# A change to a kernel

A Trainium2 kernel in raw Bass. Each change is traced through the code before it is run; then its result is given, and at the end why.

## The inputs

From the reference program:

~~~python
D_MODEL = 1024
BATCH = 1
SEQ = 512
DEPTH = 1
CHUNK = 64
Q_BLOCK = 128
MIX_WIDTH = D_MODEL
POOL_WIDTH = MIX_WIDTH // 2
POOL_WINDOWS = (2, 4, 8, 16)
POOL_GROUPS = len(POOL_WINDOWS)
POOL_GROUP_DIM = POOL_WIDTH // POOL_GROUPS
ATTN_WIDTH = MIX_WIDTH - POOL_WIDTH
DIFF_HEAD_DIM = 64
V_HEAD_DIM = 2 * DIFF_HEAD_DIM
N_DIFF_HEADS = ATTN_WIDTH // V_HEAD_DIM
IN_WIDTH = POOL_WIDTH + 3 * ATTN_WIDTH
D_FF = 2816
CONV_WIDTH = 3
ROPE_THETA = 10000.0
EPS = 1e-6
PLE_DIM = 256
ATT_HEADS = 8
ATT_HEAD_DIM = 64
KV_LATENT = 128
IDX_HEADS = 8
IDX_HEAD_DIM = 64
TOPK_MAX = 256
ATT_SCALE = ATT_HEAD_DIM ** -0.5
IDX_W_SCALE = (IDX_HEADS ** -0.5) * (IDX_HEAD_DIM ** -0.5)
REL_BUCKETS = 32
REL_MAX_DIST = 128
HG_HEADS = 4
HG_KEY_DIM = 128
HG_VAL_DIM = 128
ATT_WIDTH = ATT_HEADS * ATT_HEAD_DIM
IDX_Q_WIDTH = IDX_HEADS * IDX_HEAD_DIM
HG_KW = HG_HEADS * HG_KEY_DIM
HG_VW = HG_HEADS * HG_VAL_DIM
N_IN = sum(IN_SPLITS)
_drawn_inputs = setup_inputs
def setup_inputs(seed=0):
    out = dict(first_inputs(seed))
    for name, value in second_inputs(seed + 1).items():
        if name != "x":
            out[name + "_2"] = value
    return out
def setup_inputs(seed=0):
    import zlib
    import numpy as np
    out = dict(_drawn_inputs(seed))
    spreads = {}
    factors = {'lambda_k2': 6.949,
     'conv_b': 2.762,
     'rel_bias_2': 4.572,
     'kv_norm_g_2': 3.614,
     'kidx_norm_g_2': 3.128,
     'b_gate_2': 8.0,
     'ffn2_pre_g_2': 2.889,
     'ffn2_post_g_2': 4.305,
     'ple_pre_g_2': 18.262,
     'hgrn_lb_2': 3.087,
     'hgrn_norm_g_2': 4.877,
     'ple_post_g_2': 3.143}
    for name, (base, spread) in spreads.items():
        noise = np.random.default_rng([zlib.crc32(name.encode()), seed]).standard_normal(out[name].shape)
        drawn = base * np.exp(spread * noise) if base else spread * noise
        out[name] = __import__('jax').numpy.asarray(drawn.astype(out[name].dtype))
    for name, factor in factors.items():
        out[name] = (out[name] * factor).astype(out[name].dtype)
    return out
~~~

## The kernel

This version passes the check below. Parts that the changes do not touch are left out, as marked.

~~~python
from contextlib import ExitStack
import numpy as np
import concourse.bass as bass
from concourse import mybir
F32 = mybir.dt.float32
F32R = mybir.dt.float32r
I32 = mybir.dt.int32
ALU = mybir.AluOpType
ACT = mybir.ActivationFunctionType
AX_X = mybir.AxisListType.X
P = 128
T = 512
D = 1024
DC = D // P
FF = 2816
FC = FF // P
# ... lines 17 to 30 left out
DOWN_CHUNKS = FC // 2
SLOT = DOWN_CHUNKS * P
SLOTS = 4
# ... lines 34 to 36 left out
PARAMS = {}
_at = 0
for _name, _n in (("norm_mix_g", 8), ("norm_ffn_g", 8), ("norm_final_g", 8), ("pool_scale", 4),
# ... lines 40 to 44 left out
    PARAMS[_name] = (_at, _n)
# ... lines 46 to 53 left out
STAGES = (("proj1", 16, DC), ("wo", DC, DC), ("up1", 2 * FC, DC), ("down1", 2 * DC, DOWN_CHUNKS),
          ("up2", 2 * FC, DC), ("down2", 2 * DC, DOWN_CHUNKS), ("proj2", len(TILES2), DC),
          ("branch", 2 * DC, 4), ("out", DC, DC),
          ("up3", 2 * FC, DC), ("down3", 2 * DC, DOWN_CHUNKS), ("pproj", 2, DC), ("ple", DC, DC))
UNIT = {}
_at = 0
for _name, _n, _c in STAGES:
    UNIT[_name] = (_at, _n, _c)
# ... lines 62 to 68 stand in the diff
    for rate in rates:
        pieces, left = [], min(rate, end - at)
        while left:
            n = min(left, DC - at % DC)
            pieces.append((at // DC, at % DC, at % DC + n))
            at, left = at + n, left - n
        steps.append(pieces)
    assert at == end, (at, end)
    return steps
def closed(pieces):
    return [t for t, _, end in pieces if end == DC]
# ... lines 80 to 88 left out
TILE = {}
_uses = [0] * BANKS
def _tile(name, i, bank_):
    TILE[name, i] = (bank_, _uses[bank_])
    _uses[bank_] += 1
def _tiles(name, first, end, over=BANKS, start=0):
    for i in range(first, end):
        _tile(name, i, start + i % over)
_tiles("proj1", 0, 16, 3)
_tiles("attn", 0, HEADS, 1, 3)
_tiles("wo", 0, DC)
_tiles("up1", 0, 2 * FC)
_tiles("down1", 0, DC)
_tiles("up2", 0, 2 * FC)
_tiles("down2", 0, DC)
_tiles("proj2", 0, TILES2.index("gate0"))
_tiles("proj2", TILES2.index("gate0"), len(TILES2), 2)
_tiles("olat", 0, DSA_HEADS, 2, 2)
_tiles("hgrn", 0, HEADS, 2, 2)
_tiles("branch", 0, 2 * DC)
_tiles("out", 0, DC)
_tiles("up3", 0, 2 * FC)
_tiles("down3", 0, DC)
_tiles("pproj", 0, DC)
_tiles("ple", 0, DC)
# ... lines 114 to 170 left out
SQUARE = {n: 8 * i for i, n in enumerate(
# ... lines 172 to 214 left out
def two_blocks(nc, ins, spill, bias_rows, out):
    with ExitStack() as ctx:
# ... lines 217 to 220 left out
        def placer(start, end):
            at = [start]
            def put(name, shape, dtype=F32):
                size = (int(np.prod(shape[1:])) * 4 + 31) // 32 * 32
# ... lines 225 to 232 left out
        raw = keep("raw", [P, SLOTS, SLOT])
        w_lo = placer(raw_at, keep.at[0])("w_lo", [P, SLOTS, SLOT], F32R)
        w_hi = keep("w_hi", [P, SLOTS, SLOT], F32R)
# ... lines 236 to 240 left out
        h_hi = keep("h_hi", [P, FC, T], F32R)
        h_lo = keep("h_lo", [P, FC, T], F32R)
# ... lines 243 to 246 left out
        sum_sq = keep("sum_sq", [P, T])
        sq = keep("sq", [P, 2, T])
# ... lines 249 to 255 left out
        val = keep("val", [P, T])
# ... lines 257 to 344 left out
        def tile_bank(stage, i):
            return bank[TILE[stage, i][0]]
        def aux_bank(*name):
            return bank[BANKS + AUX[name] % AUX_BANKS]
        def tile_sem(stage, i):
            return bank_free[TILE[stage, i][0]]
        def tile_read(stage, i):
            return tile_sem(stage, i), TILE[stage, i][1] + 1
        def tile_done(stage, i):
            per_tile = 2 if stage.startswith("down") else 1
            return unit_done, UNIT[stage][0] + per_tile * (i + 1)
# ... lines 356 to 364 left out
        unit_high = sem("unit_high")
        unit_split = sem("unit_split")
        unit_done = sem("unit_done")
# ... lines 368 to 377 left out
        sq_ready = sem("sq_ready")
        sum_added = sem("sum_added")
        head_sq = sem("head_sq")
        chunk_ready = sem("chunk_ready")
# ... lines 382 to 403 left out
        high_done = sem("high_done")
        silu_ready = sem("silu_ready")
        gate_ready = sem("gate_ready")
        hidden_ready = sem("hidden_ready")
# ... lines 408 to 435 left out
        def _(sp):
            def load_unit(src, u, slot, size):
                sp.dma_start(raw[:, slot, 0:size], src).then_inc(raw_loaded[slot], 16)
            def load_stage(name):
                first, n, blocks = UNIT[name]
                src = ins["w_" + name]
                size = blocks * P
# ... lines 443 to 446 left out
                if loops:
                    with sp.Fori(0, loops) as it:
                        for j in range(SLOTS):
                            u = first + straight + j
                            sp.wait_ge(unit_done, u - SLOTS + 1 + it * SLOTS)
                            unit = src[bass.ds(it * SLOTS + (straight + j), 1), :, :]
                            load_unit(unit.rearrange("u p m -> (u p) m"), u, u % SLOTS, size)
                for i in range(straight + loops * SLOTS, n):
                    u = first + i
                    sp.wait_ge(unit_done, u - SLOTS + 1)
# ... lines 457 to 465 left out
            for name, n, _ in STAGES:
# ... lines 467 to 472 left out
        def _(pool):
            def split_unit(u, size, it=0, per_loop=0):
                slot, half = u % SLOTS, u % SLOTS
# ... lines 476 to 491 stand in the diff
                if loops > 1:
                    with pool.Fori(0, loops) as it:
                        for j in range(SLOTS):
                            split_unit(first + start + j, size, it, SLOTS)
                    start += SLOTS * loops
                for i in range(start, end):
                    split_unit(first + i, size)
            def split_for(t):
                u = UNIT["proj2"][0] + t + 3
                split_unit(u, BLOCKS_OF[u] * P)
            def make_diff(e):
# ... lines 503 to 508 left out
                src = run[:, h % 2, max(0, l - 6), :].rearrange("p (n c) -> p n c", c=2 * b)
                to = diff[:, e % 2, :].rearrange("p (n c) -> p n c", c=2 * b)
                mid = src[:, :, b - 1:b].broadcast_to([P, T // (2 * b), b])
                ins_ = pool.tensor_tensor(to[:, :, 0:b], mid, src[:, :, 0:b], ALU.subtract)
# ... lines 513 to 525 stand in the diff
            for a in range(DSA_STEPS + 4):
                if a < DSA_STEPS:
                    h, i = a // QB, a % QB
                    end, first_col = (i + 1) * P, (QB - 1 - i) * P
# ... lines 530 to 536 left out
                    pool.tensor_tensor(bias_mask[a % 2][:, 0:end], t_bias[:, h % 2, first_col:first_col + end],
                                       score[i][:, :], ALU.add).then_inc(bias_mask_ready, 1)
                if a >= 3:
                    for t in closed(FILL2[a - 3]):
                        split_for(t)
            make_diff(0)
# ... lines 543 to 555 stand in the diff
            def wait(pair):
                pe.wait_ge(pair[0], pair[1])
            def wait_bank(stage, i, turn=0):
                number, former = TILE[stage, i]
                if former:
                    pe.wait_ge(bank_free[number], former + turn)
            def unit_blocks(u, n, dst, chunk_at, hi, lo, first, last, it=0, per_loop=0, ready=None,
                            units=1):
                half = u % SLOTS
                pe.wait_ge(unit_split, u + 1 + it * per_loop)
                for c in range(n):
# ... lines 567 to 569 left out
                    wh, wl = w_hi[:, half, c * P:(c + 1) * P], w_lo[:, half, c * P:(c + 1) * P]
# ... lines 571 to 573 left out
                if units:
                    step.then_inc(unit_done, units)
            def project(stage, i, ready=None, hi=a_hi, lo=a_lo):
                first, _, blocks = UNIT[stage]
                wait_bank(stage, i)
                unit_blocks(first + i, blocks, tile_bank(stage, i), 0, hi, lo, True, True, ready=ready)
            def fill(stage, pieces):
                for t, c0, c1 in pieces:
                    u, dst = UNIT[stage][0] + t, tile_bank(stage, t)
                    if c0 == 0:
                        wait_bank(stage, t)
                        pe.wait_ge(unit_split, u + 1)
# ... lines 586 to 591 left out
                    if c1 == DC:
                        step.then_inc(unit_done, 1)
# ... lines 594 to 606 left out
            def sum_x(name):
                pe.wait_ge(sum_added, SQUARE[name] + DC)
                stat_bank_free(name)
                sum_columns(sum_sq).then_inc(total_ready, 1)
            def sum_head(group, h):
# ... lines 612 to 614 left out
                sum_columns(sq[:, h % 2, :], QB * h).then_inc(total_ready if h == HEADS - 1 else head_summed, 1)
# ... lines 616 to 657 left out
            def down(stage, turn):
# ... lines 659 to 670 left out
                wait(tile_read("proj1", t))
# ... lines 672 to 748 left out
                    first_tiles("proj2", "mixpre")
# ... lines 750 to 760 left out
                        wait(tile_read("proj2", 2))
# ... lines 762 to 773 left out
                        wait(tile_read("proj2", 7 + m // 2))
# ... lines 775 to 779 left out
                        wait(tile_read("proj2", 11 + m))
# ... lines 781 to 788 left out
                        wait(tile_read("proj2", 3 + h // 2))
# ... lines 790 to 878 left out
            for i, units in [(0, 1), (2, 0), (1, 1), (3, 2)] + [(i, 1) for i in range(4, 2 * DC)]:
                first = UNIT["branch"][0]
                wait_bank("branch", i)
                chunks = 4 * (i % 2)
                unit_blocks(first + i, 4, tile_bank("branch", i), chunks, a_hi, a_lo, True, True,
                            ready=(act_ready, SPLIT["y"] + chunks) if i < 2 else None, units=units)
# ... lines 885 to 894 left out
            for i in range(DC):
                dst, u = tile_bank("pproj", i), UNIT["pproj"][0] + i // 4
                wait_bank("pproj", i)
                pe.wait_ge(unit_split, u + 1)
# ... lines 899 to 906 left out
                step.then_inc(unit_done if i % 4 == 3 else head_ready, 1)
            total_x("post2")
            first_tiles("ple", "plepre")
# ... lines 910 to 913 left out
        def _(act):
            fn = nc.scalar.activation
            def wait(pair):
                act.wait_ge(pair[0], pair[1])
            def unit_high_part(u, it=0, per_loop=0):
                if u >= LAST_UNIT:
                    return
                slot, size = u % SLOTS, BLOCKS_OF[u] * P
                act.wait_ge(raw_loaded[slot], 16 * (u // SLOTS + 1) + it * (16 * per_loop // SLOTS))
                fn(w_hi[:, slot, 0:size], raw[:, slot, 0:size], ACT.Copy).then_inc(unit_high, 1)
            def units_done(v, it=0, per_loop=0):
                act.wait_ge(unit_done, v + it * per_loop)
                if v + 2 not in EARLY:
                    unit_high_part(v + 2, it, per_loop)
            def tile_finished(stage, i):
# ... lines 929 to 934 stand in the diff
                if q >= 2:
                    act.wait_ge(sum_added, q - 1)
                fn(sq[:, q % 2, :], src, ACT.Square).then_inc(sq_ready, 1)
# ... lines 938 to 941 left out
            def square_head(group, h, src):
                if h >= 2:
                    act.wait_ge(head_summed, h - 1 + (3 if group == "hgrn" else 0))
                fn(sq[:, h % 2, :], src[:, h, :], ACT.Square).then_inc(head_sq, 1)
            def high(c, dst):
                act.wait_ge(chunk_ready, c + 1)
                fn(dst, chunk[:, c % 2, :], ACT.Copy).then_inc(hi_ready, 1)
# ... lines 949 to 959 stand in the diff
            def highs(stage, first=0, n=DC, dst=a_hi):
                for k in range(first, first + n):
# ... lines 962 to 968 stand in the diff
                              (onehot[:, :], "c_onehot"), (rel[:, :], "rel")):
                src = ins[name].rearrange("p (g c) -> p g c", g=4) if name == "c_count" else ins[name]
                act.dma_start(dst, src).then_inc(const1_loaded, 16)
# ... lines 972 to 978 left out
            for k in range(DC):
                if k in START_UNITS:
                    unit_high_part(START_UNITS.index(k))
# ... lines 982 to 990 left out
            def keep_tile1(t):
                tile_finished("proj1", t)
# ... lines 993 to 998 left out
                fn(unrot[:, r % 2, :], tile_bank("proj1", t)[:, :], ACT.Copy).then_inc(tile_sem("proj1", t), 1)
# ... lines 1000 to 1007 left out
            for a in range(ATT_STEPS + 2):
# ... lines 1009 to 1026 left out
                if 1 <= a <= ATT_STEPS:
                    act.wait_ge(aux_ready, AUX["turn", a - 1] + 1)
                    n = ((a - 1) % QB + 1) * P
                    fn(attn_t[:, (a - 1) % 2, 0:n], aux_bank("turn", a - 1)[:, 0:n], ACT.Copy).then_inc(
                        aux_sem("turn", a - 1), 1)
# ... lines 1032 to 1043 left out
                if a >= 2 and (a - 2) % QB == QB - 1:
                    h = (a - 2) // QB
                    act.wait_ge(head_ready, h + 1)
                    fn(o1[:, h, :], tile_bank("attn", h)[:, :], ACT.Copy).then_inc(tile_sem("attn", h), 1)
                    wait(tile_read("attn", h))
                    if h == 0:
                        act.wait_ge(sum_added, DC)
                    square_head("head", h, o1)
                if a == ATT_STEPS:
                    highs("mix1", 0, 4)
            unit_high_part(UNIT["wo"][0] + 3)
# ... lines 1055 to 1061 stand in the diff
                scaled_high("norm_ffn_g", k)
            take_root("norm2", D)
            def silu_pairs(i, it=0, per_loop=0):
                first = UNIT["up1"][0]
                for j in (i, i + 1):
                    units_done(first + 2 * j + 1, it, 2 * per_loop)
                    units_done(first + 2 * j + 2, it, 2 * per_loop)
                    act.wait_ge(gate_ready, j + 1 + it * per_loop)
                    fn(silu[:, :], gate[:, :], ACT.Silu).then_inc(silu_ready, 1)
            silu_pairs(0)
            with act.Fori(0, FC // 2 - 2) as it:
# ... lines 1073 to 1079 stand in the diff
            def silus(stage, turn):
                first = UNIT[stage][0]
                slots = [gate, silu]
                def one(i, it=0, per_loop=0):
                    if i:
                        units_done(first + 2 * i + 1, it, 2 * per_loop)
                    act.wait_ge(tile_sem(stage, 2 * i), TILE[stage, 2 * i][1] + 1 + it * (2 * per_loop // BANKS))
                    fn(slots[i % 2][:, :], slots[i % 2][:, :], ACT.Silu).then_inc(silu_ready, 1)
                    if i:
                        units_done(first + 2 * i + 2, it, 2 * per_loop)
                one(0)
                one(1)
                with act.Fori(0, FC // 2 - 2) as it:
                    one(2, it, 2)
                    one(3, it, 2)
                one(FC - 2)
# ... lines 1096 to 1114 left out
            def keep_gate(n):
                s = SPILLED["gate"] + n - TILES2.index("gate0")
                tile_finished("proj2", n)
                act.wait_ge(spill_out[s % 2], 16 * (s // 2))
                fn(spill_slot[s % 2][:, :], tile_bank("proj2", n)[:, :], ACT.Copy).then_inc(tile_sem("proj2", n), 1)
                wait(tile_read("proj2", n))
                act.dma_start(spill[s], spill_slot[s % 2][:, :]).then_inc(spill_out[s % 2], 16)
            for n, name in enumerate(TILES2[:LEAD2]):
# ... lines 1123 to 1127 left out
                    tile_finished("proj2", n)
                if kind in ("ckv", "kidx"):
                    wait(tile_read("proj2", n))
                    fn(sq[:, n, :], (ckv_raw, kidx_raw)[n][:, :], ACT.Square).then_inc(head_sq, 1)
                elif kind in SPILLED:
                    s = SPILLED[kind] + t
                    wait(tile_read("proj2", n))
# ... lines 1135 to 1265 left out
            def open_gates(m):
                act.wait_ge(gates_scaled, m + 1)
                for n in range(2):
                    slot = gates_in[:, 2 * (m % 2) + n, :]
# ... lines 1270 to 1272 left out
                tile_finished("branch", 2 * m)
                tile_finished("branch", 2 * m + 1)
# ... lines 1275 to 1288 left out
            for i in range(DC):
# ... lines 1290 to 1293 left out
                fn(p_proj[:, i, :], tile_bank("pproj", i)[:, :], ACT.Copy).then_inc(tile_sem("pproj", i), 1)
# ... lines 1295 to 1297 left out
            for i in range(DC + 1):
                if i < DC:
                    if i >= 2:
                        tile_finished("ple", i)
                    wait(tile_read("ple", i))
# ... lines 1303 to 1307 left out
        def _(dve):
            v = nc.vector
            steps = [0]
            def step(ins_, it=0, per_loop=0):
                steps[0] += 1
                ins_.then_inc(dve_step, 1)
                dve.wait_ge(dve_step, steps[0] + (it * per_loop if per_loop else 0))
            def wait(pair):
                dve.wait_ge(pair[0], pair[1])
# ... lines 1317 to 1329 left out
            def norm_heads(group, src, g, before):
                invert(group, HEADS * QB)
                make_diagonal()
                for h in range(HEADS):
# ... lines 1334 to 1340 left out
                    if h:
                        dve.wait_ge(chunk_ready, c)
                    v.scalar_tensor_tensor(chunk[:, c % 2, :], src[:, h, :], g(h), rstd[:, :], ALU.mult,
                                           ALU.mult).then_inc(chunk_ready, 1)
                    made(c)
                low(before + HEADS - 1, a_lo[:, 3 + HEADS, :], a_hi[:, 3 + HEADS, :])
            def rsqrt(name):
                invert(name)
                make_diagonal()
                take_rstd(name)
            def low(c, dst, hi):
                dve.wait_ge(hi_ready, c + 1)
                v.tensor_tensor(dst, chunk[:, c % 2, :], hi.bitcast(F32), ALU.subtract).then_inc(act_ready, 1)
            def made(c):
                dve.wait_ge(chunk_ready, c + 1)
# ... lines 1356 to 1367 stand in the diff
                c0 = SPLIT[stage]
                for k in range(DC + 1):
                    if k < DC:
                        slot_free(c0 + k)
                        v.scalar_tensor_tensor(chunk[:, (c0 + k) % 2, :], x[:, k, :], prm(g, k), rstd[:, :],
                                               ALU.mult, ALU.mult).then_inc(chunk_ready, 1)
# ... lines 1374 to 1376 left out
            def add_square(stage, k):
                q = SQUARE[stage] + k
                dve.wait_ge(sq_ready, q + 1)
                if k == 0:
                    v.tensor_copy(sum_sq[:, :], sq[:, q % 2, :]).then_inc(sum_added, 1)
# ... lines 1382 to 1395 stand in the diff
                    if k < DC:
                        if last_read is not None:
                            wait(last_read(k))
# ... lines 1399 to 1401 left out
                                                    ALU.mult, ALU.mult))
                        v.tensor_tensor(x[:, k, :], x[:, k, :], chunk[:, k % 2, :], ALU.add).then_inc(signal, 1)
                    if k and square_stage:
# ... lines 1405 to 1410 stand in the diff
            v.memset(neg_row[:, 64:P], 0.0)
            step(v.memset(one_row[:, :], 1.0))
            dve.wait_ge(par_loaded, 16)
            for k in range(DC):
                scaled_low("norm1", "norm_mix_g", k)
                add_square("norm1", k)
            dve.sem_inc(chunk_ready, DC)
            for name, factor in (("attn_norm_g", 1.0 - LAM_INIT), ("ffn1_post_g", 0.5), ("ffn2_post_g", 0.5)):
                first, n = PARAMS[name]
# ... lines 1420 to 1425 left out
            step(v.tensor_scalar(turns[:, :], angle[:, :], float(1 / (2 * np.pi)), ROUND, ALU.mult, ALU.add))
# ... lines 1427 to 1431 left out
            v.tensor_scalar(cos[:, :], cos[:, :], -1.0, float(np.pi / 2), ALU.mult, ALU.add).then_inc(trig_in, 1)
            step(v.tensor_tensor(lam_in[:, 0:3:2, :], lam_in[:, 0:3:2, :], lam_in[:, 1:4:2, :], ALU.mult))
            v.tensor_reduce(small[:, 1:3], lam_in[:, 0:3:2, :], AX_X, ALU.add).then_inc(lam_sum, 1)
            lb = PARAMS["hgrn_lb0"][0]
            v.tensor_tensor(small[:, 32:36], par[:, lb:lb + 4], par[:, lb + 4:lb + 8], ALU.subtract).then_inc(
# ... lines 1437 to 1443 left out
            def take_tile1(t):
# ... lines 1445 to 1447 left out
                wait(tile_done("proj1", t))
# ... lines 1449 to 1454 left out
                v.tensor_tensor(dst, tile_bank("proj1", t)[:, :], rstd[:, :], ALU.mult).then_inc(
                    tile_sem("proj1", t), 1)
            def rotate(t):
                _, r = aux_of_tile1(t)
                raw_q = unrot[:, r % 2, :]
                dst = (q1, k1)[r % 2][:, r // 2, :]
                wait(tile_read("proj1", t))
# ... lines 1462 to 1468 left out
                v.tensor_tensor(dst, dst, rope_a[:, :], ALU.add).then_inc(rope_done, 1)
                dve.wait_ge(rope_done, r + 1)
            def pool_difference(t):
                g = TILES1[t][1]
                w = WINDOWS[g]
                wait(tile_read("proj1", t))
# ... lines 1475 to 1483 left out
                v.tensor_tensor(diff_[:, 0:w], rope_a[:, 0:w], token[:, 0:w], ALU.subtract).then_inc(pool_ready, 1)
# ... lines 1485 to 1491 left out
            for a in range(ATT_STEPS + 1):
# ... lines 1493 to 1501 left out
                if a:
# ... lines 1503 to 1506 left out
                    if b >= 2:
                        dve.wait_ge(aux_ready, AUX["turn", b - 2] + 1)
# ... lines 1509 to 1513 left out
                    v.scalar_tensor_tensor(attn[:, b % 2, 0:end], p0, small[:, 16 + s:17 + s], p1, ALU.mult,
                                           ALU.add).then_inc(attn_ready, 1)
# ... lines 1516 to 1526 left out
            for g in range(4):
# ... lines 1528 to 1530 left out
                step(v.tensor_scalar(chunk[:, c % 2, :], aux_bank("pool", g)[:, :], prm("pool_scale", g), None,
                                     ALU.mult))
                dve.sem_inc(aux_sem("pool", g), 1)
                dve.sem_inc(chunk_ready, 1)
                low(c, a_lo[:, g, :], a_hi[:, g, :])
            norm_heads("head", o1, lambda h: prm("attn_norm_g", h), SPLIT["mix1"] + 4)
# ... lines 1537 to 1544 stand in the diff
                dve.wait_ge(bias_out[n], 16 * (DSA_HEADS // 2))
# ... lines 1546 to 1563 stand in the diff
                                                    ALU.mult, ALU.add), it, per)
                        step(v.scalar_tensor_tensor(dst[:, 2:T], b[:, 0:T - 2], tap("conv_w0", i), dst[:, 2:T],
# ... lines 1566 to 1580 stand in the diff
                if k < DC:
                    v.scalar_tensor_tensor(x[:, k, :], x[:, k, :], prm("norm_final_g", k), rstd[:, :], ALU.mult,
# ... lines 1583 to 1618 stand in the diff
            def take_tile2(n):
                name = TILES2[n]
                kind, t = name.rstrip("0123456789"), int(name[len(name.rstrip("0123456789")):] or 0)
                wait(tile_done("proj2", n))
# ... lines 1623 to 1627 left out
                elif kind == "qa":
# ... lines 1629 to 1631 left out
                elif kind == "i":
# ... lines 1633 to 1638 left out
                v.tensor_tensor(dst, tile_bank("proj2", n)[:, :], rstd_mix[:, :], ALU.mult).then_inc(
                    tile_sem("proj2", n), 1)
            def norm_keys(name):
# ... lines 1642 to 1644 left out
                wait(tile_read("proj2", n))
# ... lines 1646 to 1655 left out
            def index_step(s):
# ... lines 1657 to 1662 left out
                else:
                    v.scalar_tensor_tensor(score[i][:, :], relu[:, s % 2, 0:w], widx[:, i, h:h + 1],
                                           score[i][:, :], ALU.mult, ALU.add).then_inc(relu_used, 1)
# ... lines 1666 to 1729 left out
            def make_keys(h):
# ... lines 1731 to 1734 left out
                v.tensor_scalar(hf[:, s, :], hf[:, s, :], small[:, 40 + h:41 + h], small[:, 36 + h:37 + h],
                                ALU.mult, ALU.add).then_inc(f_ready, 1)
                dve.wait_ge(f_ready, h + 1)
                v.tensor_scalar(hk[:, s, :], hf[:, s, :], -1.0, 1.0, ALU.mult, ALU.add).then_inc(k_ready, 1)
# ... lines 1739 to 1763 left out
            def split_for(t):
                u = UNIT["proj2"][0] + t + 3
                size = BLOCKS_OF[u] * P
                dve.wait_ge(unit_high, u + 1)
                dve.wait_ge(unit_split, u)
                v.tensor_tensor(w_lo[:, u % SLOTS, 0:size], raw[:, u % SLOTS, 0:size],
                                w_hi[:, u % SLOTS, 0:size].bitcast(F32), ALU.subtract).then_inc(unit_split, 1)
# ... lines 1771 to 1789 left out
                for t in closed(pieces):
                    split_for(t)
            for t in range(4):
# ... lines 1793 to 1798 stand in the diff
                for n in range(2):
                    slot = gates_in[:, 2 * (m % 2) + n, :]
                    scaled = v.tensor_tensor(slot, slot, rstd_mix[:, :], ALU.mult)
# ... lines 1802 to 1808 left out
            for m in range(DC):
                c = SPLIT["merged"] + m
                dve.wait_ge(gates_open, 2 * m + 2)
                for n in range(2):
                    wait(tile_done("branch", 2 * m + n))
                    v.tensor_tensor(gated[:, n, :], gates_in[:, 2 * (m % 2) + n, :],
                                    tile_bank("branch", 2 * m + n)[:, :], ALU.mult).then_inc(
                        tile_sem("branch", 2 * m + n), 1)
                    wait(tile_read("branch", 2 * m + n))
                slot_free(c)
                v.tensor_tensor(chunk[:, c % 2, :], gated[:, 0, :], gated[:, 1, :], ALU.add).then_inc(
                    chunk_ready, 1)
                if m + 1 < DC:
# ... lines 1822 to 1831 stand in the diff
                n = SPLIT["p"] + c
                slot_free(n)
                v.tensor_copy(chunk[:, n % 2, :], pe_in[:, c, :]).then_inc(chunk_ready, 1)
# ... lines 1835 to 1847 stand in the diff
                    dve.wait_ge(ple_open, k)
                    wait(tile_read("pproj", k - 1))
                    v.tensor_tensor(p_proj[:, k - 1, :], p_proj[:, k - 1, :], slots[(k - 1) % 2][:, :],
                                    ALU.mult).then_inc(y_ready, 1)
                    dve.wait_ge(y_ready, k)
                if k >= 2:
                    add_square("plepost", k - 2)
            add_square("plepost", DC - 1)
# ... lines 1856 to 1866 left out
def _layout(i):
    w2 = i["w_in_2"][0]
    at = {}
# ... lines 1870 to 1872 left out
        at[name] = pos
# ... lines 1874 to 1876 left out
        first = at[name] + P * int(tile[len(name):] or 0)
# ... lines 1878 to 1882 left out
    proj1 = np.concatenate([w1[:, first1[kind] + h * P:first1[kind] + (h + 1) * P] for kind, h in TILES1], axis=1)
    up1 = i["w_up"][0]
# ... lines 1885 to 1942 left out
~~~

## The check

Each version is built for the chip and then run in the instruction-level simulator with its race detector on. The run must end, and the outputs must be finite and agree with the reference within bounds. A version can fail by a data race, a semaphore race, a deadlock, NaN or inf, wrong values, a read of memory that it has not written, or a refusal by the build. The simulator fills memory that was never written with NaN and refuses most reads of bytes that still belong to an earlier tile. The race detector takes semaphore waits and drains, with what follows from them, as order. Queue order serves between TensorE's matmuls and transposes, except in the row-tile case below; on another engine it does not order a compute instruction's write after an earlier compute instruction's read, whatever the distance. It also counts as data races, when nothing orders them, two engines on one PSUM bank and 32-partition quadrant, reads included; two matmuls from different row tiles of one tiling mode into one bank and quadrant; and two Pool instructions in which different Q7 cores both read or both write the same 16 partitions, the cores being counted from each operand's start partition. A wait on an engine's compute instruction covers its earlier compute instructions. Most reads of SBUF or PSUM bytes last written under another tensor's name are refused, padding included.

## Change 1, to the kernel above

~~~diff
--- before.py
+++ after.py
@@ -62,7 +62,6 @@
     _at += _n
 START_UNITS = [0, 2, 4]
 EARLY = {UNIT[name][0] + 3 for name in ("proj1", "wo", "up1", "up2", "proj2", "branch", "out", "up3", "ple")}
-POOL_SUMS = {"up2": "pre1", "proj2": "mixpre", "up3": "pre2", "ple": "plepre"}
 BLOCKS_OF = [c for _, n, c in STAGES for _i in range(n)]
 def spread(first_tile, end_tile, rates):
     steps, at, end = [], first_tile * DC, end_tile * DC
@@ -476,16 +475,6 @@
                 hi, lo, src = w_hi[:, half, 0:size], w_lo[:, half, 0:size], raw[:, slot, 0:size]
                 pool.wait_ge(unit_high, u + 1 + it * per_loop)
                 pool.tensor_tensor(lo, src, hi.bitcast(F32), ALU.subtract).then_inc(unit_split, 1)
-            def add_squares(stage):
-                for k in range(1, DC):
-                    q = SQUARE[stage] + k
-                    pool.wait_ge(sq_ready, q + 1)
-                    if k == 1:
-                        pool.tensor_tensor(sum_sq[:, :], sq[:, 0, :], sq[:, 1, :], ALU.add).then_inc(sum_added, 2)
-                    else:
-                        pool.wait_ge(sum_added, q)
-                        pool.tensor_tensor(sum_sq[:, :], sum_sq[:, :], sq[:, q % 2, :], ALU.add).then_inc(
-                            sum_added, 1)
             def split_units(name, start, end):
                 first, size = UNIT[name][0], UNIT[name][2] * P
                 loops = max(0, end - start) // SLOTS
@@ -513,13 +502,9 @@
                 if b <= 32:
                     ins_ = pool.tensor_tensor(to[:, :, b:2 * b], src[:, :, b:2 * b], mid, ALU.subtract)
                 ins_.then_inc(diff_ready, 1)
-            for name, n, _ in STAGES[:6]:
-                split_units(name, 0, min(n, SLOTS))
-                if name in POOL_SUMS:
-                    add_squares(POOL_SUMS[name])
-                split_units(name, SLOTS, n)
-            split_units("proj2", 0, SLOTS)
-            add_squares("mixpre")
+            split_units("proj1", 0, UNIT["proj1"][1])
+            split_units("wo", 0, SLOTS)
+            pool.wait_ge(unit_split, UNIT["proj2"][0] + SLOTS)
             split_units("proj2", SLOTS, LEAD2 + 3)
             pool.wait_ge(const2_loaded, 16 * 3)
             pool.wait_ge(rstd_ready, STAT["kidx"] + 1)
@@ -543,13 +528,6 @@
             for e in range(HGRN_STEPS):
                 if e + 1 < HGRN_STEPS:
                     make_diff(e + 1)
-            pool.wait_ge(unit_split, UNIT["branch"][0] + 3)
-            split_units("branch", 3, 2 * DC)
-            for name, n, _ in STAGES[8:]:
-                split_units(name, 0, min(n, SLOTS))
-                if name in POOL_SUMS:
-                    add_squares(POOL_SUMS[name])
-                split_units(name, SLOTS, n)
         @block.tensor
         def _(pe):
             mm = nc.tensor.matmul
@@ -929,6 +907,12 @@
                 per_tile = 2 if stage.startswith("down") else 1
                 for n in range(per_tile):
                     units_done(UNIT[stage][0] + per_tile * i + n + 1)
+            def last_tile_finished(stage):
+                v = UNIT[stage][0] + UNIT[stage][1]
+                if stage.startswith("down"):
+                    units_done(v - 1)
+                unit_high_part(v + 2)
+                act.wait_ge(unit_done, v)
             def square(stage, k, src, made):
                 q = SQUARE[stage] + k
                 wait(made)
@@ -949,11 +933,12 @@
             def scaled_high(g, k):
                 fn(a_hi[:, k, :], x[:, k, :], ACT.Copy, scale=prm(g, k)).then_inc(hi_ready, 1)
             def scaled_highs(stage, g, before, units):
-                unit_high_part(UNIT[units][0] + 3)
                 for k in range(DC):
                     act.wait_ge(x_ready, before + k + 1)
                     scaled_high(g, k)
                     square(stage, k, x[:, k, :], (x_ready, before + k + 1))
+                    if k == 3:
+                        unit_high_part(UNIT[units][0] + 3)
                 take_root(stage, D)
                 for n in range(2):
                     units_done(UNIT[units][0] + n + 1)
@@ -962,7 +947,10 @@
                     high(SPLIT[stage] + k, dst[:, k, :])
             def keep_branch(stage, square_stage):
                 for k in range(DC):
-                    tile_finished(stage, k)
+                    if k == DC - 1:
+                        last_tile_finished(stage)
+                    else:
+                        tile_finished(stage, k)
                     square(square_stage, k, tile_bank(stage, k)[:, :], tile_done(stage, k))
                     fn(y[:, k, :], tile_bank(stage, k)[:, :], ACT.Copy).then_inc(tile_sem(stage, k), 1)
             for dst, name in ((rot[:, :], "c_rot"), (pool_w[:, :, :], "pool_w"), (count[:, :, :], "c_count"),
@@ -1055,7 +1043,10 @@
             take_root("head", P, HEADS * QB)
             highs("mix1", 4, 4)
             for k in range(DC):
-                tile_finished("wo", k)
+                if k == DC - 1:
+                    last_tile_finished("wo")
+                else:
+                    tile_finished("wo", k)
                 square("norm2", k, x[:, k, :], tile_read("wo", k))
             unit_high_part(UNIT["up1"][0] + 3)
             for k in range(DC):
@@ -1073,7 +1064,10 @@
                 silu_pairs(2, it, 2)
             silu_pairs(FC - 2)
             for k in range(DC):
-                tile_finished("down1", k)
+                if k == DC - 1:
+                    last_tile_finished("down1")
+                else:
+                    tile_finished("down1", k)
                 square("final1", k, x[:, k, :], tile_read("down1", k))
             take_root("final1", D)
             scaled_highs("pre1", "ffn1_pre_g", 0, "up2")
@@ -1356,12 +1350,18 @@
             def slot_free(c):
                 if c >= 2:
                     dve.wait_ge(act_ready, c - 1)
+            def split_unit(u, it=0, per_loop=0):
+                slot, size = u % SLOTS, BLOCKS_OF[u] * P
+                dve.wait_ge(unit_high, u + 1 + it * per_loop)
+                v.tensor_tensor(w_lo[:, slot, 0:size], raw[:, slot, 0:size], w_hi[:, slot, 0:size].bitcast(F32),
+                                ALU.subtract).then_inc(unit_split, 1)
             def scaled_low(stage, g, k):
                 dve.wait_ge(hi_ready, SPLIT[stage] + k + 1)
                 v.scalar_tensor_tensor(a_lo[:, k, :], x[:, k, :], prm(g, k), a_hi[:, k, :].bitcast(F32), ALU.mult,
                                        ALU.subtract).then_inc(act_ready, 1)
-            def scaled_done(stage):
+            def scaled_done(stage, units):
                 dve.sem_inc(chunk_ready, DC)
+                split_unit(UNIT[units][0] + 3)
                 rsqrt(stage)
             def norm_to_split(name, stage, g):
                 rsqrt(name)
@@ -1382,14 +1382,29 @@
                 else:
                     dve.wait_ge(sum_added, q)
                     v.tensor_tensor(sum_sq[:, :], sum_sq[:, :], sq[:, q % 2, :], ALU.add).then_inc(sum_added, 1)
+            def splits_after(stage, k):
+                u = UNIT[stage][0]
+                if stage.startswith("down"):
+                    if k < DC - 1:
+                        split_unit(u + 2 * k + 3)
+                        split_unit(u + 2 * k + 4)
+                elif 0 < k < DC - 1:
+                    split_unit(u + k + 3)
+            def late_splits(stage, k):
+                u = UNIT[stage][0]
+                if stage.startswith("down") and k == DC - 2:
+                    split_unit(u + 2 * DC + 1)
+                    split_unit(u + 2 * DC + 2)
+                if not stage.startswith("down") and k == DC - 1:
+                    split_unit(u + DC + 2)
             def add_tiles(stage, square_stage):
-                for k in range(DC + 1):
-                    if k < DC:
-                        wait(tile_done(stage, k))
-                        v.tensor_tensor(x[:, k, :], x[:, k, :], tile_bank(stage, k)[:, :], ALU.add).then_inc(
-                            tile_sem(stage, k), 1)
-                    if k:
-                        add_square(square_stage, k - 1)
+                for k in range(DC):
+                    wait(tile_done(stage, k))
+                    v.tensor_tensor(x[:, k, :], x[:, k, :], tile_bank(stage, k)[:, :], ALU.add).then_inc(
+                        tile_sem(stage, k), 1)
+                    splits_after(stage, k)
+                    add_square(square_stage, k)
+                    late_splits(stage, k)
             def add_branch(name, g, src, last_read, signal, before, square_stage=None, split=None):
                 rsqrt(name)
                 for k in range(DC + 1):
@@ -1405,6 +1420,7 @@
                         add_square(square_stage, k - 1)
                     if k and split:
                         scaled_low(split[0], split[1], k - 1)
+                        add_square(split[0], k - 1)
             v.memset(pool_in[:, :, 0:PAD], 0.0)
             v.memset(pool_s[:, :, 0:PAD], 0.0)
             v.memset(neg_row[:, 0:64], NEG)
@@ -1537,8 +1553,7 @@
             add_tiles("wo", "norm2")
             for k in range(DC):
                 scaled_low("norm2", "norm_ffn_g", k)
-            dve.sem_inc(chunk_ready, DC)
-            rsqrt("norm2")
+            scaled_done("norm2", "up1")
             def hidden_at(buf, it, j):
                 return buf[:, bass.ds(it * 2 + j, 1), :].rearrange("p k t -> p (k t)")
             for n in range(2):
@@ -1546,18 +1561,19 @@
             first = UNIT["up1"][0]
             per = 14
             b = sq[:, 0, :]
-            at_loop = steps[0]
-            with dve.Fori(0, FC // 2) as it:
+            def conv_pairs(turn, it=0, skip=0):
                 def tap(name, tile):
-                    at = PARAMS[name][0] + tile
+                    at = PARAMS[name][0] + 4 * turn + tile
                     return par[:, bass.ds(it * 4 + at, 1)]
                 for j in range(2):
                     for n, dst in ((0, gate), (1, val)):
                         i = 2 * j + n
-                        dve.wait_ge(unit_done, first + i + 1 + it * 4)
+                        dve.wait_ge(unit_done, first + 4 * turn + i + 1 + it * 4)
                         v.tensor_tensor(b[:, :], tile_bank("up1", i)[:, :], rstd[:, :], ALU.mult).then_inc(
                             tile_sem("up1", i), 1)
-                        dve.wait_ge(tile_sem("up1", i), TILE["up1", i][1] + 1 + it)
+                        dve.wait_ge(tile_sem("up1", i), TILE["up1", i][1] + 1 + turn + it)
+                        if i >= skip:
+                            split_unit(first + 4 * turn + i + 3, it, 4)
                         step(v.tensor_scalar(dst[:, :], b[:, :], tap("conv_w2", i), tap("conv_b", i), ALU.mult,
                                              ALU.add), it, per)
                         step(v.scalar_tensor_tensor(dst[:, 1:T], b[:, 0:T - 1], tap("conv_w1", i), dst[:, 1:T],
@@ -1566,15 +1582,21 @@
                                                     ALU.mult, ALU.add), it, per)
                         if n == 0:
                             dve.sem_inc(gate_ready, 1)
-                    dve.wait_ge(silu_ready, it * 2 + (j + 1))
+                    at = 2 * turn + j
+                    dve.wait_ge(silu_ready, it * 2 + (at + 1))
                     step(v.tensor_tensor(val[:, :], silu[:, :], val[:, :], ALU.mult), it, per)
-                    v.tensor_scalar(hidden_at(h_hi, it, j), val[:, :], 1.0, None, ALU.mult).then_inc(high_done, 1)
-                    dve.wait_ge(high_done, it * 2 + (j + 1))
-                    v.tensor_tensor(hidden_at(h_lo, it, j), val[:, :], hidden_at(h_hi, it, j).bitcast(F32),
+                    v.tensor_scalar(hidden_at(h_hi, it, at), val[:, :], 1.0, None, ALU.mult).then_inc(high_done, 1)
+                    dve.wait_ge(high_done, it * 2 + (at + 1))
+                    v.tensor_tensor(hidden_at(h_lo, it, at), val[:, :], hidden_at(h_hi, it, at).bitcast(F32),
                                     ALU.subtract).then_inc(hidden_ready, 1)
-                    dve.wait_ge(hidden_ready, it * 2 + (j + 1))
+                    dve.wait_ge(hidden_ready, it * 2 + (at + 1))
+            conv_pairs(0, skip=1)
+            at_loop = steps[0]
+            with dve.Fori(0, FC // 2 - 2) as it:
+                conv_pairs(1, it)
             assert steps[0] - at_loop == per
-            steps[0] += per * (FC // 2 - 1)
+            steps[0] += per * (FC // 2 - 3)
+            conv_pairs(FC // 2 - 1)
             add_tiles("down1", "final1")
             rsqrt("final1")
             for k in range(DC + 1):
@@ -1583,36 +1605,50 @@
                                            ALU.mult).then_inc(x_ready, 1)
                 if k:
                     scaled_low("pre1", "ffn1_pre_g", k - 1)
-            scaled_done("pre1")
+                    add_square("pre1", k - 1)
+            scaled_done("pre1", "up2")
             def hiddens(stage, turn):
                 first = UNIT[stage][0]
                 slots = [gate, silu]
-                with dve.Fori(0, FC // 2) as it:
+                def pairs(at, it=0, skip=0):
+                    u0 = first + 4 * at
                     for j in range(2):
-                        (g, g_uses), (u, u_uses) = TILE[stage, 2 * j], TILE[stage, 2 * j + 1]
-                        dve.wait_ge(unit_done, first + 2 * j + 1 + it * 4)
+                        (g, g_uses), (u, u_uses) = TILE[stage, 4 * at + 2 * j], TILE[stage, 4 * at + 2 * j + 1]
+                        n = FC * turn + 2 * at + j + 1
+                        dve.wait_ge(unit_done, u0 + 2 * j + 1 + it * 4)
                         v.tensor_tensor(slots[j][:, :], bank[g][:, :], rstd[:, :], ALU.mult).then_inc(bank_free[g], 1)
-                        dve.wait_ge(unit_done, first + 2 * j + 2 + it * 4)
+                        if 2 * j >= skip:
+                            split_unit(u0 + 2 * j + 3, it, 4)
+                        dve.wait_ge(unit_done, u0 + 2 * j + 2 + it * 4)
                         v.tensor_tensor(val[:, :], bank[u][:, :], rstd[:, :], ALU.mult).then_inc(bank_free[u], 1)
                         dve.wait_ge(bank_free[u], u_uses + 1 + it)
-                        dve.wait_ge(silu_ready, FC * turn + j + 1 + it * 2)
+                        dve.wait_ge(silu_ready, n + it * 2)
                         step(v.tensor_tensor(val[:, :], slots[j][:, :], val[:, :], ALU.mult), it, 2)
-                        v.tensor_scalar(hidden_at(h_hi, it, j), val[:, :], 1.0, None, ALU.mult).then_inc(
+                        v.tensor_scalar(hidden_at(h_hi, it, 2 * at + j), val[:, :], 1.0, None, ALU.mult).then_inc(
                             high_done, 1)
-                        dve.wait_ge(high_done, FC * turn + j + 1 + it * 2)
-                        v.tensor_tensor(hidden_at(h_lo, it, j), val[:, :],
-                                        hidden_at(h_hi, it, j).bitcast(F32), ALU.subtract).then_inc(
+                        dve.wait_ge(high_done, n + it * 2)
+                        v.tensor_tensor(hidden_at(h_lo, it, 2 * at + j), val[:, :],
+                                        hidden_at(h_hi, it, 2 * at + j).bitcast(F32), ALU.subtract).then_inc(
                             hidden_ready, 1)
-                        dve.wait_ge(hidden_ready, FC * turn + j + 1 + it * 2)
-                steps[0] += 2 * (FC // 2 - 1)
+                        dve.wait_ge(hidden_ready, n + it * 2)
+                        split_unit(u0 + 2 * j + 4, it, 4)
+                pairs(0, skip=1)
+                with dve.Fori(0, FC // 2 - 2) as it:
+                    pairs(1, it)
+                steps[0] += 2 * (FC // 2 - 3)
+                pairs(FC // 2 - 1)
             def branch_kept(stage, square_stage):
                 for k in range(DC):
+                    wait(tile_done(stage, k))
+                    splits_after(stage, k)
                     add_square(square_stage, k)
+                    late_splits(stage, k)
             hiddens("up2", 1)
             branch_kept("down2", "post1")
             add_branch("post1", "ffn1_post_g", y, lambda k: tile_read("down2", k), x_ready, DC,
                        split=("mixpre", "mix_pre_g"))
             dve.sem_inc(chunk_ready, DC)
+            split_unit(UNIT["proj2"][0] + 3)
             invert("mixpre")
             make_diagonal()
             take_rstd("mixpre", rstd_mix)
@@ -1793,6 +1829,7 @@
                 dve.wait_ge(hi_ready, SPLIT["y"] + t + 1)
                 v.tensor_tensor(a_lo[:, t, :], ya[:, t, :], a_hi[:, t, :].bitcast(F32), ALU.subtract).then_inc(
                     act_ready, 1)
+            split_unit(UNIT["branch"][0] + 3)
             dve.wait_ge(hg_loaded, 16 * HEADS)
             def scale_gates(m):
                 dve.wait_ge(gates_loaded[m % 2], 32 * (m // 2 + 1))
@@ -1822,10 +1859,13 @@
                     scale_gates(m + 1)
                 made(c)
                 low(c, h_lo[:, m, :], h_hi[:, m, :])
+                for u in (2 * m + 3, 2 * m + 4) if m else (4,):
+                    split_unit(UNIT["branch"][0] + u)
+            split_unit(UNIT["out"][0] + 3)
             branch_kept("out", "postmix")
             add_branch("postmix", "mix_post_g", y, lambda k: tile_read("out", k), x_ready, 2 * DC,
                        split=("pre2", "ffn2_pre_g"))
-            scaled_done("pre2")
+            scaled_done("pre2", "up3")
             hiddens("up3", 2)
             for c in range(2):
                 dve.wait_ge(p_loaded, 32)
@@ -1835,13 +1875,17 @@
                 made(n)
                 low(n, a_hi[:, 2 + c, :], a_hi[:, c, :])
             branch_kept("down3", "post2")
+            for i in (1, 2):
+                split_unit(UNIT["ple"][0] + i)
             add_branch("post2", "ffn2_post_g", y, lambda k: tile_read("down3", k), x_ready, 3 * DC,
                        split=("plepre", "ple_pre_g"))
-            scaled_done("plepre")
+            scaled_done("plepre", "ple")
             slots = [gate, silu]
             for k in range(DC + 1):
                 if k < DC:
                     wait(tile_done("ple", k))
+                    if 0 < k < 5:
+                        split_unit(UNIT["ple"][0] + k + 3)
                     v.tensor_tensor(slots[k % 2][:, :], tile_bank("ple", k)[:, :], rstd[:, :], ALU.mult).then_inc(
                         tile_sem("ple", k), 1)
                 if k:
~~~

### Trace

1. Hunks in order.
 - `POOL_SUMS` and Pool's `add_squares` go (`sq`, `sum_sq`, `sq_ready`, `sum_added`).
 - Pool keeps the splits of proj1, of four wo units and of part of proj2, and gains `pool.wait_ge(unit_split, UNIT["proj2"][0] + SLOTS)`. Its splits from branch+3 onward go.
 - ACT gains `last_tile_finished`. In `scaled_highs` the +3 high part moves to k == 3.
 - DVE gains `split_unit`, `splits_after` and `late_splits` (`raw`, `w_lo`, `w_hi`, `unit_high`, `unit_split`).
 - `add_tiles` loses its one-tile skew. `add_branch` and the final1 loop add squares.
 - The up1 and `hiddens` loops peel their first and last trips.
 - Splits are placed in the branch, out, down3 and ple stretches.

2. Is every unit split exactly once, in order? Bases: proj1 0, wo 16, up1 24, down1 68, up2 84, down2 128, proj2 144.
 - Pool does 0..15 and 16..19.
 - `add_tiles("wo")` at k=1..6 gives 20..25, `late_splits` at k=7 gives 26, and `scaled_done("norm2", "up1")` gives 27.
 - `conv_pairs(0, skip=1)` gives 28..30, the loop 31..66, and turn 10 gives 67..70.
 - down1 k=0 gives 71, 72; k=6 gives 83, 84, and later 85, 86. `scaled_done` gives 87.
 - `hiddens` pair 0 gives 88..90, the loop 91..126, the last pair 127..130.
 - down2 gives 131..146, then 147 at `split_unit(UNIT["proj2"][0] + 3)`.
 The count is then 148, exactly Pool's wait.

3. The later part, with b the branch base. The loop's m=0 gives b+4, m=1 gives b+5 and b+6, m=7 gives b+17 and b+18, which are out+1 and out+2. Then come out+3, out+4..out+9 and up3+2 (out+10). After up3+3, `hiddens` ends at down3+2. down3 gives down3+3..down3+18, the last being ple+0. Then ple+1, ple+2, ple+3, and k=1..4 give ple+4..ple+7. No gap and no repeat.

4. Do peeled trips keep sizes and slots constant inside `Fori`? The up1 loop covers 31..66, all eight blocks. Units 68..70, with eleven blocks, fall in the peeled last trip. The up2 loop covers 91..126. Each trip advances four units, so `u % SLOTS` is fixed.

5. Counters of `step`. A conv turn makes 2 × (2 × 3 + 1) = 14. The loop has nine trips: one traced plus `per * (FC // 2 - 3)` = 8 more. `hiddens` makes 2 a trip with the same correction. The wait on `tile_sem("up1", i)` is former + 1 + turn + `it`. `silu_ready` uses `at = 2 * turn + j` and ends at 22. In `hiddens`, n = 22·turn + 2·at + j + 1, and `TILE[stage, 4 * at + 2 * j]` brings in the use count for the peeled trip. These agree.

6. Does a new DVE split overwrite bytes PE still reads? `w_lo` lies over `raw`. For unit 20, slot 0: DVE waits `tile_done("wo", 1)`, unit_done ≥ 18, so unit 16 is finished. For 85 and 86, ACT's high of each comes after `raw_loaded`, whose DMA waits for unit_done ≥ u − 3; `split_unit` waits `unit_high`. ACT's read of `raw` is covered by that same wait. The next load waits for `unit_done`, which PE raises only after its `unit_split` wait. The in-place subtraction uses identical patterns, and the existing DVE `split_for` has the same operands.

7. Can two engines' increments of `unit_split` mix? At proj2, Pool's wait for 148 follows DVE's last split. Later `split_for` on DVE waits `unit_split` ≥ u, and Pool has no splits left after proj2.
 At wo, Pool increments for 18 and 19 while DVE's split of 20 waits only for `unit_high` 21 and unit_done 18. If PE consumed wo tile by tile, unit_done 18 would prove only splits 16 and 17, and PE's wait for 19 could be met by DVE. But `EARLY` contains wo+3, ACT issues `unit_high_part(UNIT["wo"][0] + 3)` before the second half of mix1, and Pool splits four units first: marks of a stage whose first four tiles are opened together. In that case any wo `unit_done` follows split 19. PE's wo lines are left out, so this stays the exposed point without being a shown fault.

8. Can ACT's moved high parts block? For wo, v = 24: tile 6 waits for 23 and makes unit 25; `last_tile_finished` makes 26 before waiting for 24. Unit 26's load needs unit_done ≥ 23. For down1, v = 84: 84 is made at k=6, then 85 after unit_done 83, then 86. DVE's late splits at k=6 wait for those, while PE already has split 83 from `splits_after`. Unit 87 at k == 3 needs unit_done ≥ 84, already true.

9. Deadlock in the gated stages? In `silu_pairs`, both `units_done` calls precede the wait for `gate_ready`, so DVE's splits find their highs. In `silus`, 2i+1 is released before the `tile_sem` wait and 2i+2 after the silu; DVE splits 2j+3 after its gate read and 2j+4 after the product. Unit up2+3 is split in `scaled_done` before `rsqrt`, so first tiles needing four units are not starved. ACT then reaches `units_done(first + 2)`, which supplies +4.

10. Branch order on PE is 0, 2, 1, 3. DVE at m=0 waits for unit_done b+2, needing splits b..b+2; b+3 is split before the loop. m=1 needs b+3, m=2 needs b+4 (made at m=0) and b+5 (m=1). Highs for 2m+3 and 2m+4 come from `tile_finished("branch", ...)` for the same m. The b+3 and out+3 high lines are left out. At ple, k=1 needs the high of ple+4, due when tile 1 is finished. The printed loop starts `tile_finished` at i=2, so tiles 0 and 1 are served in unseen lines.

11. Sums on DVE. `add_square` copies at k=0 and adds with a wait on `sum_added` q; the total over eight is again 8. ACT's square k waits for q − 1, meaning addition k−2, made one `add_branch` iteration earlier: no cycle. `sum_sq` is overwritten at pre1 only after `rsqrt("final1")`, and similarly after post1, postmix and post2; that chain needs PE's column sum. In `add_tiles`, square k waits for DVE's read of tile k, which precedes `add_square` k.

12. PSUM sharing: `branch_kept` adds a wait on `tile_done` but no PSUM access. In `add_tiles`, ACT's square reads `x`, not the bank. `sq[:, 0, :]` as conv scratch is rewritten by final1's square only after `tile_read("down1", 0)`, later on DVE than conv's last waited step.

13. Forecast: the unit sequence, loop peeling, high parts and sums all agree, and no printed line shows a fault. The riskiest new access is DVE's split of unit 20 beside Pool's of 18 and 19, closed if the wo tiles open four at a time as `EARLY` indicates; otherwise a semaphore race. The second risk is a hang from an unseen high part's place. A pass is more likely.

Verdict before the run: it passes the check (chance of passing: 71 in 100).

### Result

The version failed with a semaphore race.

~~~text
SemaphoreRace: DVE (I-9177) increments semaphore 105:unit_split from 20 to 21 and is not ordered after PE (I-1898)'s wait for it >= 20, which can be met by Pool (I-787) (incremented it to 20) and also by this update: on hardware the wait may pass after either.
~~~

## Trying a fix

Step 7 names this fault: DVE's split of unit 20, in `splits_after`, takes `unit_split` from 20 to 21 unordered after Pool's increment to 20, which PE's wait for 20 counts. DVE must see 20, `UNIT["wo"][0] + SLOTS`, once at this handover.

~~~diff
--- before.py
+++ after.py
@@ -1551,4 +1551,5 @@
                 low(c, a_lo[:, g, :], a_hi[:, g, :])
             norm_heads("head", o1, lambda h: prm("attn_norm_g", h), SPLIT["mix1"] + 4)
+            dve.wait_ge(unit_split, UNIT["wo"][0] + SLOTS)
             add_tiles("wo", "norm2")
             for k in range(DC):
~~~

The wait puts every DVE split after Pool's increment to 20, so none can meet a PE wait counted on Pool's wo splits. It should not block: Pool's four wo splits need only loads and ACT's high parts, the last issued before `take_root("head")`. The later handover to Pool already waits for 148, and the last splits before branch+3 are likely DVE's own. The remaining risk is a second fault at an unseen high part of branch, out or ple; a pass is more likely. Chance of passing: 82 in 100.

The patched version passed the check.

The pass confirms that the wait closes the handover at wo, by simulator only; the patched version was not run on a chip. It cures the fault and keeps all of change 1. It orders slightly more than the fault needs: the adds of tiles 0 and 1, which come before DVE's first split, now also wait for Pool's last wo split. The try's "must" is too strict: DVE's splits could instead be ordered after the PE waits that count Pool's last increments. No run tested separately the forecast's "likely" owner of the splits before branch+3, which rests on left-out lines. No other printed handover needs mending.

## Why change 1 failed

For a wait for at least a count, an increment that the wait did not count is safe when it is ordered after the wait, or after the increments that the wait counted. The message reports that DVE's increment to 21 is not ordered after PE's wait for 20. Nothing printed orders it after Pool's increment to 20, which that wait counts, either. Before the change Pool made every wo split, so the uncounted increments came from the engine that made the counted ones.

A chip can be harmed (not run): engines are independent and ordered only by semaphores, as the Trainium skill's architecture page says. With Pool late, PE could read `w_lo` of unit 19 before it is written.

The trace in hindsight. Step 7 reached the very place and kept it as "the exposed point", but leaned on a false premise for "In that case any wo `unit_done` follows split 19." It took `EARLY`, ACT's early `unit_high_part(UNIT["wo"][0] + 3)` and Pool's four splits as signs that PE opens four tiles together. Those lines place the making of high and low parts; none orders PE's wait for 20 before unit_done 18. Step 13 repeated the inference ("as `EARLY` indicates"); its other branch, "otherwise a semaphore race", is what happened.

The printed lines gave the test. `unit_blocks` waits `unit_split` ≥ u + 1 for its own unit only, so unit_done 18 need not vouch for split 19. The diff also guards the opposite handover with `pool.wait_ge(unit_split, UNIT["proj2"][0] + SLOTS)`, and DVE's `split_for` waits `unit_split` ≥ u. The new `split_unit` has no such wait, and nothing printed between it and Pool's last wo split supplies one.

The recounts of units in steps 2 and 3 stand.

To carry over. When a change hands the increments of one counting semaphore from one engine to another, find the line that orders the new engine's increments after the old one's last count, or after every wait that they could meet in its place. Waits on consumers of earlier counts do not replace it.
